# A change to a kernel

A Trainium2 kernel in Tile for eight cores. Each change is traced through the code before it is run; then its result is given, and at the end why.

## The inputs

From the reference program:

~~~python
D_MODEL = 1024
BATCH = 1
SEQ = 2048
DEPTH = 2
CHUNK = 64
PLE_DIM = 256
N_A = DEPTH // 2
N_B = DEPTH - N_A
POOL_WINDOWS = (2, 4, 8, 16)
N_POOL_GROUPS = len(POOL_WINDOWS)
POOL_GROUP_DIM = D_MODEL // N_POOL_GROUPS
POOL_WMAX = max(POOL_WINDOWS)
SB_HEADS = 16
SB_HEAD_DIM = D_MODEL // SB_HEADS
SB_SCALE = SB_HEAD_DIM ** -0.5
Q_BLOCK = 128
EPS = 1e-6
kernel_name = "yoco_pool_stickbreaking_hybrid"
_drawn_inputs = setup_float32
def setup_float32(seed: int = 0) -> dict:
    key = jax.random.key(0)
    ks = jax.random.split(key, 20)
    D, C = D_MODEL, POOL_GROUP_DIM
    f32 = jnp.float32
    def nrm(k, shape, fan_in, gain=1.0):
        return jax.random.normal(k, shape, f32) * (gain * fan_in ** -0.5)
    def gain(k, shape):
        return 1.0 + 0.05 * jax.random.normal(k, shape, f32)
    return {
        "x": jax.random.normal(ks[0], (BATCH, SEQ, D), f32),
        "p": jax.random.normal(ks[1], (DEPTH, BATCH, SEQ, PLE_DIM), f32),
        "a_norm": gain(ks[2], (N_A, D)),
        "a_w_in": nrm(ks[3], (N_A, D, 2 * D), D),
        "a_w_group": nrm(ks[4], (N_A, N_POOL_GROUPS, C, C), C),
        "a_scale": gain(ks[5], (N_A, D)),
        "a_w_out": nrm(ks[6], (N_A, D, D), D, 0.5),
        "kv_norm": gain(ks[7], (D,)),
        "w_kv": nrm(ks[8], (D, 2 * D), D),
        "k_norm": gain(ks[9], (SB_HEAD_DIM,)),
        "b_norm": gain(ks[10], (N_B, D)),
        "b_w_in": nrm(ks[11], (N_B, D, 2 * D), D),
        "b_q_norm": gain(ks[12], (N_B, SB_HEAD_DIM)),
        "b_w_out": nrm(ks[13], (N_B, D, D), D, 0.5),
        "ple_w": nrm(ks[14], (DEPTH, PLE_DIM, D), PLE_DIM, 0.5),
        "ple_gate_w": nrm(ks[15], (DEPTH, D, D), D),
    }
def setup_float32(seed=0):
    import zlib
    import numpy as np
    out = dict(_drawn_inputs(seed))
    spreads = {}
    factors = {'a_norm': 3.169,
     'a_scale': 4.426,
     'kv_norm': 6.002,
     'k_norm': 8.0,
     'b_norm': 5.954,
     'b_q_norm': 8.0}
    for name, (base, spread) in spreads.items():
        noise = np.random.default_rng([zlib.crc32(name.encode()), seed]).standard_normal(out[name].shape)
        drawn = base * np.exp(spread * noise) if base else spread * noise
        out[name] = __import__('jax').numpy.asarray(drawn.astype(out[name].dtype))
    for name, factor in factors.items():
        out[name] = (out[name] * factor).astype(out[name].dtype)
    return out
def setup_inputs():
    return {k: jnp.asarray(v).astype(jnp.bfloat16) for k, v in setup_float32(0).items()}
~~~

## The kernel

This version passes the check below.

~~~python
import numpy as np
import ml_dtypes
import concourse.bass as bass
import concourse.tile as tile
from concourse import mybir
from contextlib import ExitStack
F32 = mybir.dt.float32
BF16 = mybir.dt.bfloat16
F16 = mybir.dt.float16
I32 = mybir.dt.int32
ACT = mybir.ActivationFunctionType
ALU = mybir.AluOpType
AX = mybir.AxisListType
PSUM = bass.MemoryType.PSUM
D = 1024
KT = 8
EPS = 1e-6
NC = 8
GROUPS = [list(range(8))]
WINDOWS = (2, 4, 8, 16)
def input_shard_spec() -> dict[str, tuple]:
    return {}
SEG = 64
ORD = (0, 4, 1, 5, 2, 6, 3, 7)
def _band_tables():
    t = np.arange(128)[None, :]
    s = np.arange(128)[:, None]
    k = np.arange(16)[:, None]
    th = np.arange(16)[None, :]
    def one(first, segs):
        size = 128 // segs
        main = np.zeros((128, 4, 128), np.float32)
        halo = np.zeros((32, 4, segs, 16), np.float32)
        out = np.zeros((128, 640), np.float32)
        for g, w in enumerate(WINDOWS):
            cnt = np.minimum(t + 1, w) if first else np.full_like(t, w)
            main[:, g] = np.where((s <= t) & (s > t - w) & (s // size == t // size), 1.0 / cnt, 0.0) - (s == t)
            if not first:
                for x in range(segs):
                    lo = 16 * (x + 2 - segs)
                    halo[lo:lo + 16, g, x] = np.where(k - 16 > th - w, 1.0 / w, 0.0)
        out[:, 0:512] = main.reshape(128, 512)
        out[:32, 512:512 + 64 * segs] = halo.reshape(32, 64 * segs)
        return out
    return np.concatenate([one(c == 0, 1) for c in range(NC)] + [one(False, 2)], axis=0)
def _const_table():
    ident = np.eye(128, dtype=np.float32)
    flip = ident[::-1].copy()
    swap = np.roll(ident, SEG, axis=0)
    flip64 = flip @ swap
    p = np.arange(128)[:, None]
    c = np.arange(128)[None, :]
    mask = np.where(c <= p, -1e30, 0.0)
    step = np.where(p == c + 1, 1.0, 0.0) - ident
    ones = np.where(p == 0, 1.0, 0.0) + 0.0 * c
    edge = np.where((p == 0) & (c == 127), 1.0, 0.0)
    bf = np.concatenate([mask, swap @ mask, ident], axis=1).astype(ml_dtypes.bfloat16).view(np.uint16)
    hf = np.concatenate([ident, flip, flip64, swap, step, ones, edge, swap @ step, swap @ ones, swap @ edge],
                        axis=1).astype(np.float16).view(np.uint16)
    return np.concatenate([bf, hf], axis=1).view(ml_dtypes.bfloat16)
def kernel(tc: tile.TileContext, ins: dict, outs: list) -> None:
    nc = tc.nc
    out = outs[0]
    bands_d = nc.inline_tensor(_band_tables().astype(np.float16), name="bands")
    const_d = nc.inline_tensor(_const_table(), name="consts")
    pid = nc.sync.partition_id()
    outer, stage_a = ExitStack(), ExitStack()
    def pool(es, name, bufs, **kw):
        return es.enter_context(tc.tile_pool(name=name, bufs=bufs, **kw))
    cp = pool(outer, "const", 1)
    kp = pool(outer, "keep", 1)
    sp = pool(outer, "small", 2)
    b1p = pool(outer, "b1", 2)
    bk = pool(outer, "b1keep", 1)
    psB = pool(outer, "psB", 2, space=PSUM)
    wa = pool(stage_a, "wA", 1)
    aa = pool(stage_a, "actA", 1)
    psA = pool(stage_a, "psA", 3, space=PSUM)
    consts = cp.tile([128, 13 * 128], BF16, name="consts_sb")
    nc.scalar.dma_start(out=consts[:, 256:512], in_=const_d[:, 256:512])
    ident = consts[:, 256:384]
    masks = [consts[:, 128 * n:128 * n + 128] for n in range(2)]
    (ident16, flip16, flip64, swap16, step16, ones16, edge16, step16s, ones16s, edge16s) = [
        consts[:, 128 * n:128 * n + 128].bitcast(F16) for n in range(3, 13)]
    band_sb = [cp.tile([128, 640], F16, name=f"band{h}") for h in range(2)]
    grow = cp.tile([32, 128], BF16, name="grow")
    hrow = cp.tile([2, 128], BF16, name="hrow")
    for n, src in enumerate([ins["a_norm"][0, :], ins["a_scale"][0, :], ins["b_norm"][0, :], ins["kv_norm"][:]]):
        nc.scalar.dma_start(out=grow[8 * n:8 * n + 8, :], in_=src.rearrange("(kt p) -> kt p", p=128))
    x_sb = [aa.tile([128, D], BF16, name=f"x{h}") for h in range(2)]
    xh_sb = [aa.tile([128, D], BF16, name=f"xo{h}", tag=f"sg{h}") for h in range(2)]
    half = cp.tile([128, 8], F32, name="half")
    nc.gpsimd.memset(half[:], -0.5)
    warm = cp.tile([128, 1], F32, name="warm")
    nc.vector.memset(warm[:], 0.0)
    nc.scalar.activation(warm[:], warm[:], ACT.Sigmoid)
    for h in range(2):
        for q in range(1, 4):
            nc.gpsimd.memset(xh_sb[h][32 * q:32 * q + 32, :], 0.0)
    def rows(dst, src, h):
        if h == 0:
            nc.sync.dma_start(out=dst[:, :], in_=src[bass.ds(pid * 128, 128), :])
        else:
            for x in range(2):
                nc.sync.dma_start(out=dst[64 * x:64 * x + 64, :], in_=src[bass.ds(pid * 64 + 1024 + 512 * x, 64), :])
    def load_x(h):
        rows(x_sb[h], ins["x"][0], h)
        if h == 0:
            prev = (pid + 15) % 16
            nc.sync.dma_start(out=xh_sb[h][0:32, :], in_=ins["x"][0, bass.ds(prev * 128 + 96, 32), :])
        else:
            for x in range(2):
                nc.sync.dma_start(out=xh_sb[h][16 * x:16 * x + 16, :],
                                  in_=ins["x"][0, bass.ds(pid * 64 + 1008 + 512 * x, 16), :])
    def load_w(p_, src, cols, name, splits=1, after=None):
        w = p_.tile([128, src.shape[0] // 128, cols], BF16, tag=name, name=name)
        v = src.rearrange("(kt p) n -> p kt n", p=128)
        step = cols // splits
        for s in range(splits):
            ld = nc.sync.dma_start(out=w[:, :, s * step:(s + 1) * step], in_=v[:, :, s * step:(s + 1) * step])
            if after is not None:
                tc.add_manual_dep(ld.ins, after.ins.name,
                                  mybir.DependencyInfo(mybir.DependencyClass.Sync, mybir.DependencyReason.DATA),
                                  reason="load behind the exchange")
        return w
    load_x(0)
    nc.sync.dma_start(out=band_sb[0][:], in_=bands_d[bass.ds(pid * 128, 128), :])
    w_in = wa.tile([128, KT, 2048], BF16, name="w_in")
    w_in_v = ins["a_w_in"][0].rearrange("(kt p) n -> p kt n", p=128)
    for s in range(4):
        nc.sync.dma_start(out=w_in[:, :, s * 512:(s + 1) * 512], in_=w_in_v[:, :, s * 512:(s + 1) * 512])
        if s == 0:
            load_x(1)
            nc.sync.dma_start(out=band_sb[1][:], in_=bands_d[1024:1152, :])
    w_grp = wa.tile([128, 4, 2, 256], BF16, name="w_grp")
    nc.sync.dma_start(out=w_grp[:], in_=ins["a_w_group"][0].rearrange("g (ct p) d -> p g ct d", p=128))
    w_out = load_w(wa, ins["a_w_out"][0], D, "w_out", 2)
    p_sb = []
    for h in range(2):
        pt = aa.tile([128, 256], BF16, name=f"p0{h}")
        rows(pt, ins["p"][0, 0], h)
        p_sb.append(pt)
    for n, src in enumerate([ins["k_norm"].rearrange("(o h p) -> o h p", o=1, h=1),
                             ins["b_q_norm"].rearrange("o (h p) -> o h p", h=1)]):
        nc.sync.dma_start(out=hrow[n:n + 1, :].rearrange("o (h p) -> o h p", h=2), in_=src.to_broadcast([1, 2, 64]))
    ple0 = load_w(wa, ins["ple_w"][0], D, "ple0")
    gate0 = load_w(wa, ins["ple_gate_w"][0], D, "gate0", 2)
    nc.sync.dma_start(out=consts[:, 512:], in_=const_d[:, 512:])
    nc.sync.dma_start(out=consts[:, 0:256], in_=const_d[:, 0:256])
    w4r = bk.tile([128, KT, 512], BF16, name="w4r", tag="kv")
    w4 = kp.tile([128, KT, 512], F16, name="w4")
    for n, (src, off) in enumerate([
        (ins["b_w_in"][0], 0), (ins["w_kv"], 0), (ins["w_kv"], 1024), (ins["b_w_in"][0], 1024),
    ]):
        v = src.rearrange("(kt p) n -> p kt n", p=128)
        nc.sync.dma_start(out=w4r[:, :, n * 128:(n + 1) * 128], in_=v[:, :, bass.ds(pid * 128 + off, 128)])
    ple1 = load_w(kp, ins["ple_w"][1], D, "ple1")
    p1_sb = []
    for h in range(2):
        pt = kp.tile([128, 256], BF16, name=f"p1{h}")
        rows(pt, ins["p"][1, 0], h)
        p1_sb.append(pt)
    zeros = cp.tile([128, 1], F32, name="zeros")
    nc.gpsimd.memset(zeros[:], 0.0)
    gps0 = psA.tile([128, 1024], BF16, tag="d0", name="gT")
    nc.tensor.transpose(gps0[:, 0:32], grow[:], ident[0:32, 0:32])
    gains = cp.tile([128, 32], F32, name="gains")
    nc.vector.tensor_copy(gains[:], gps0[:, 0:32])
    a_norm, a_scale = gains[:, 0:8], gains[:, 8:16]
    def rsqrt(ss, n, inv, tag):
        v = sp.tile([128, n], F32, name="rs_v", tag=f"{tag}v")
        nc.vector.tensor_scalar(v[:], ss, inv, EPS, op0=ALU.mult, op1=ALU.add)
        y = sp.tile([128, n], I32, name="rs_y", tag=f"{tag}y")
        nc.vector.tensor_scalar(y[:], v[:].bitcast(I32), -0.5, float(0x5F3759DF), op0=ALU.mult, op1=ALU.add)
        yf = y[:].bitcast(F32)
        t = sp.tile([128, n], F32, name="rs_t", tag=f"{tag}t")
        for _ in range(2):
            nc.vector.scalar_tensor_tensor(t[:], yf, -0.5, v[:], op0=ALU.mult, op1=ALU.mult)
            nc.vector.tensor_tensor(t[:], t[:], yf, op=ALU.mult)
            nc.vector.scalar_tensor_tensor(yf, t[:], 1.5, yf, op0=ALU.add, op1=ALU.mult)
        return yf
    def transposes(src, perm, dst_ps, n=KT):
        for kt in range(n):
            nc.tensor.transpose(dst_ps[:, kt * 128:(kt + 1) * 128], src[:, kt * 128:(kt + 1) * 128], perm)
    class Stream:
        def __init__(self, act, ps, sfx):
            self.act, self.ps, self.sfx = act, ps, sfx
            self.n = 0
        def sb(self, shape, dtype, tag, name=None):
            self.n += 1
            return self.act.tile(shape, dtype, tag=f"{tag}{self.sfx}", name=f"{name or tag}{self.sfx}_{self.n}")
        def d(self, dtype=F32):
            self.n += 1
            return self.ps.tile([128, 512 if dtype == F32 else 1024], dtype, tag=f"d{self.sfx}",
                                name=f"d{self.sfx}_{self.n}")
    def phase_a(h, S):
        stat = cp.tile([128, 2], F32, name=f"statA{h}")
        nc.vector.memset(stat[:], 1.0)
        junk = S.sb([128, D], BF16, "xab")
        junk2 = S.sb([128, D], BF16, "hn")
        nc.vector.tensor_tensor_reduce(junk[:], x_sb[h][:], x_sb[h][:], 1.0, 0.0, ALU.mult, ALU.add, stat[:, 0:1])
        nc.scalar.activation(junk2[0:32, :], xh_sb[h][0:32, :], ACT.Square, accum_out=stat[0:32, 1:2])
        rA = rsqrt(stat[:], 2, 1.0 / D, f"rA{h}")
        segs = 1 + h
        hw = 640 + 64 * segs
        bs = S.sb([128, 768], F16, "xs")
        nc.vector.tensor_scalar(bs[:, 0:512], band_sb[h][:, 0:512], rA[:, 0:1], None, op0=ALU.mult)
        nc.vector.tensor_scalar(bs[:, 640:hw], band_sb[h][:, 512:hw - 128], rA[:, 1:2], None, op0=ALU.mult)
        nc.vector.tensor_scalar(bs[:, 512:640], ident16, rA[:, 0:1], None, op0=ALU.mult)
        yield "stat"
        hpT = S.sb([128, KT, 512], F16, "hpT")
        for kt in range(KT):
            ps = S.d()
            nc.tensor.matmul(ps[:], lhsT=x_sb[h][:, kt * 128:(kt + 1) * 128], rhs=bs[:, 0:512],
                             start=True, stop=False, skip_group_check=True)
            nc.tensor.matmul(ps[:].rearrange("p (g t) -> p g t", g=4 * segs)[:, :, 0:16],
                             lhsT=xh_sb[h][:, kt * 128:(kt + 1) * 128],
                             rhs=bs[:, 640:hw].rearrange("p (g t) -> p g t", g=4 * segs),
                             start=False, stop=True, skip_group_check=True)
            if kt % 2:
                nc.scalar.activation(hpT[:, kt, :], ps[:], ACT.Copy, scale=a_norm[:, kt:kt + 1])
            else:
                nc.vector.tensor_scalar(hpT[:, kt, :], ps[:], a_norm[:, kt:kt + 1], None, op0=ALU.mult)
        yield "pool"
        hT = S.sb([128, KT, 128], F16, "hT")
        for q in range(2):
            tps = S.d()
            for kt in range(4 * q, 4 * q + 4):
                nc.tensor.matmul(tps[:, (kt % 4) * 128:(kt % 4) * 128 + 128], lhsT=x_sb[h][:, kt * 128:(kt + 1) * 128],
                                 rhs=bs[:, 512:640], start=True, stop=True)
            nc.vector.tensor_tensor(hT[:, 4 * q:4 * q + 4, :], tps[:].rearrange("p (a b) -> p a b", a=4),
                                    a_norm[:, 4 * q:4 * q + 4].unsqueeze(2).to_broadcast([128, 4, 128]), op=ALU.mult)
        yield "h"
        pooT = S.sb([128, KT, 128], F16, "pooT")
        for half in range(2):
            ps = S.d()
            for c in range(4):
                ct = half * 4 + c
                for kt in range(KT):
                    nc.tensor.matmul(ps[:, c * 128:(c + 1) * 128], lhsT=w_in[:, kt, ct * 128:(ct + 1) * 128],
                                     rhs=hpT[:, kt, (ct // 2) * 128:(ct // 2 + 1) * 128],
                                     start=kt == 0, stop=kt == KT - 1)
            nc.scalar.copy(pooT[:, half * 4:half * 4 + 4, :].rearrange("p a b -> p (a b)"), ps[:])
            yield f"u{half}"
        zs = S.sb([128, KT, 128], F16, "zs")
        for half in range(2):
            ps = S.d()
            for c in range(4):
                ct = half * 4 + c
                for kt in range(KT):
                    nc.tensor.matmul(ps[:, c * 128:(c + 1) * 128],
                                     lhsT=w_in[:, kt, 1024 + ct * 128:1024 + (ct + 1) * 128],
                                     rhs=hT[:, kt, :], start=kt == 0, stop=kt == KT - 1)
            zsl = zs[:, half * 4:half * 4 + 4, :]
            nc.scalar.activation(zsl.rearrange("p a b -> p (a b)"), ps[:], ACT.Sigmoid)
            for c in range(4):
                ct = half * 4 + c
                nc.vector.scalar_tensor_tensor(zs[:, ct, :], ps[:, c * 128:(c + 1) * 128],
                                               a_scale[:, ct:ct + 1], zs[:, ct, :], op0=ALU.mult, op1=ALU.mult)
            yield f"z{half}"
        yT = S.sb([128, KT, 128], F16, "hT")
        for half in range(2):
            ps = S.d()
            for c in range(4):
                dt_ = half * 4 + c
                g, dd = dt_ // 2, dt_ % 2
                for ct in range(2):
                    nc.tensor.matmul(ps[:, c * 128:(c + 1) * 128], lhsT=w_grp[:, g, ct, dd * 128:(dd + 1) * 128],
                                     rhs=pooT[:, 2 * g + ct, :], start=ct == 0, stop=ct == 1)
            nc.vector.tensor_tensor(yT[:, half * 4:half * 4 + 4, :].rearrange("p a b -> p (a b)"), ps[:],
                                    zs[:, half * 4:half * 4 + 4, :].rearrange("p a b -> p (a b)"), op=ALU.mult)
        yield "g"
        xa = S.sb([128, D], F32, "xa")
        xab = S.sb([128, D], BF16, "xab")
        for n in range(2):
            sl = slice(n * 512, (n + 1) * 512)
            ps = S.d()
            for kt in range(KT):
                nc.tensor.matmul(ps[:], lhsT=yT[:, kt, :], rhs=w_out[:, kt, sl], start=kt == 0, stop=kt == KT - 1)
            nc.vector.tensor_tensor(xa[:, sl], ps[:], x_sb[h][:, sl], op=ALU.add)
            nc.scalar.copy(xab[:, sl], xa[:, sl])
            yield f"o{n}"
        pps = S.d(BF16)
        transposes(p_sb[h], ident, pps, 2)
        pT = S.sb([128, 2, 128], BF16, "pT")
        nc.scalar.copy(pT[:].rearrange("p a b -> p (a b)"), pps[:, 0:256])
        tps = S.d(BF16)
        transposes(xab, ident, tps)
        xaT = S.sb([128, KT, 128], BF16, "pooT")
        flat = xaT[:].rearrange("p a b -> p (a b)")
        nc.vector.tensor_copy(flat[:, 0:512], tps[:, 0:512])
        nc.scalar.copy(flat[:, 512:1024], tps[:, 512:1024])
        yield "t"
        x1 = x1s[h] = kp.tile([128, D], F32, name=f"x1{h}")
        st = sp.tile([128, 2], F32, name=f"st{h}", tag=f"st{h}")
        junk = S.sb([128, D], BF16, "xab")
        for n in range(2):
            sl = slice(n * 512, (n + 1) * 512)
            gps = S.d()
            for kt in range(KT):
                nc.tensor.matmul(gps[:], lhsT=xaT[:, kt, :], rhs=gate0[:, kt, sl], start=kt == 0, stop=kt == KT - 1)
            sg = S.sb([128, 512], F32, "sg")
            nc.scalar.activation(sg[:], gps[:], ACT.Sigmoid)
            lps = S.d()
            for kt in range(2):
                nc.tensor.matmul(lps[:], lhsT=pT[:, kt, :], rhs=ple0[:, kt, sl], start=kt == 0, stop=kt == 1)
            nc.vector.tensor_tensor(sg[:], lps[:], sg[:], op=ALU.mult)
            nc.vector.tensor_tensor(x1[:, sl], xa[:, sl], sg[:], op=ALU.add)
            nc.scalar.activation(junk[:, sl], x1[:, sl], ACT.Square, accum_out=st[:, n:n + 1])
            yield f"G{n}"
        nc.vector.tensor_tensor(st[:, 0:1], st[:, 0:1], st[:, 1:2], op=ALU.add)
        r1 = rsqrt(st[:, 0:1], 1, 1.0 / D, f"r1{h}")
        yield "r"
        xn = S.sb([128, D], F16, "hn")
        tps = S.d(F16)
        xs = xss[h] = kp.tile([128, D], F16, name=f"xs{h}")
        for n in range(2):
            nc.vector.tensor_scalar(xn[:, n * 512:(n + 1) * 512], x1[:, n * 512:(n + 1) * 512], r1[:, 0:1], None,
                                    op0=ALU.mult)
        yield "n"
        for n in range(2):
            sl = slice(n * 512, (n + 1) * 512)
            transposes(xn[:, sl], flip16, tps[:, sl], 4)
            (nc.scalar.copy, nc.vector.tensor_copy)[n](xs[:, sl], tps[:, sl])
        yield "x"
    def exchange(dst, src, pattern, kind):
        with tc.collective(replica_groups=GROUPS, shared_outs=[dst], sems=1) as cc:
            (recv,) = cc.sems
            inc = cc.remote_dma_broadcast_einops(dst, src, remote_sem=recv, **{kind: pattern})
            cc.wait_inc(recv, inc, acquire=[dst], expected_ns=6500)
    for n in range(4):
        for kt in range(KT):
            gi = 16 if n in (0, 3) else 24
            nc.gpsimd.tensor_scalar(w4[:, kt, n * 128:(n + 1) * 128], w4r[:, kt, n * 128:(n + 1) * 128],
                                    gains[:, gi + kt:gi + kt + 1], 1.0, op0=ALU.mult, op1=ALU.mult)
    kvz = bk.tile([128, 3, 16, 128], F16, name="kv", tag="kv")
    kT, vv, zz = kvz[:, 0], kvz[:, 1], kvz[:, 2]
    qp = bk.tile([128, 16, 2, 128], F16, name="qp")
    qkn = [bk.tile([128, 2, 3, 128], F16, name=f"qkn{n}") for n in range(2)]
    for n in range(2):
        nc.gpsimd.memset(qkn[n][:], 0.0)
    xall = [kp.tile([128, 8, D], F16, name="xall0", tag="xall0"), None]
    x1s, xss = [None, None], [None, None]
    def rsqrt_ops(eng, ss, n, inv, tag):
        v = sp.tile([128, n], F32, name="rs_v", tag=f"{tag}v")
        y = sp.tile([128, n], I32, name="rs_y", tag=f"{tag}y")
        t = sp.tile([128, n], F32, name="rs_t", tag=f"{tag}t")
        yf = y[:].bitcast(F32)
        if eng is nc.gpsimd:
            return [
                lambda: eng.tensor_scalar(v[:], ss, inv, EPS, op0=ALU.mult, op1=ALU.add),
                lambda: eng.tensor_tensor(yf, v[:], half[:, 0:n], op=ALU.pow),
            ], yf
        ops = [
            lambda: eng.tensor_scalar(v[:], ss, inv, EPS, op0=ALU.mult, op1=ALU.add),
            lambda: eng.tensor_scalar(y[:], v[:].bitcast(I32), -0.5, float(0x5F3759DF), op0=ALU.mult, op1=ALU.add),
        ]
        for _ in range(2):
            ops += [
                lambda: eng.scalar_tensor_tensor(t[:], yf, -0.5, v[:], op0=ALU.mult, op1=ALU.mult),
                lambda: eng.tensor_tensor(t[:], t[:], yf, op=ALU.mult),
                lambda: eng.scalar_tensor_tensor(yf, t[:], 1.5, yf, op0=ALU.add, op1=ALU.mult),
            ]
        return ops, yf
    class B1:
        def __init__(self, g):
            self.g = g
            self.raw = b1p.tile([128, 2, 256], F32, name=f"raw{g}", tag="raw")
            self.sq = b1p.tile([128, 2, 256], F32, name=f"sq{g}", tag="sq", bufs=1)
            self.ps, self.sgz = [None, None], [None, None]
        def mm(self, a, part):
            i = 2 * self.g + a
            if part == 0:
                self.ps[a] = psB.tile([128, 512], F32, tag="d", name=f"b{self.g}{a}")
            for kt in range(4 * part, 4 * part + 4):
                if i < 8:
                    lhsT = xall[0][:, i, kt * 128:(kt + 1) * 128]
                else:
                    lhsT = self.rows[a][:, kt * 128:(kt + 1) * 128]
                self.last = nc.tensor.matmul(self.ps[a][:], lhsT=lhsT,
                                             rhs=w4[:, kt, :], start=kt == 0, stop=kt == KT - 1)
        def pack(self, a):
            i = 2 * self.g + a
            r, c = 2 * (i % 4), 64 if i < 12 else 0
            self.rows = getattr(self, "rows", {})
            self.rows[a] = pa.tile([128, D], F16, name=f"rows{i}", tag="rows", bufs=2)
            nc.gpsimd.tensor_copy(self.rows[a][:].rearrange("p (k r c) -> p k r c", k=KT, r=2),
                                  xall[1][:, r:r + 2, :].rearrange("p r (k c) -> p k r c", k=KT)[:, :, :, c:c + 64])
        def evac(self, a, eng):
            ps, slot = self.ps[a], 15 - 2 * self.g - a
            nc.scalar.copy(self.raw[:, a, :], ps[:, 0:256])
            if eng is nc.vector:
                nc.scalar.activation(self.sq[:, a, :], ps[:, 0:256], ACT.Square)
            nc.scalar.copy(kvz[:, 1:3, slot, :], ps[:, 256:512].rearrange("p (b c) -> p b c", b=2))
            self.sgz[a] = b1p.tile([128, 128], F32, name=f"sgz{self.g}{a}", tag="sgz")
            nc.scalar.activation(self.sgz[a][:], ps[:, 384:512], ACT.Sigmoid)
        def spread(self, a, eng):
            slot, raw = 15 - 2 * self.g - a, self.raw[:, a, :]
            if eng is not nc.vector:
                eng.tensor_tensor(self.sq[:, a, :], raw, raw, op=ALU.mult)
            (nc.gpsimd if self.g > 2 else eng).tensor_tensor(zz[:, slot, :], zz[:, slot, :], self.sgz[a][:], op=ALU.mult)
        def chain(self, eng):
            ssum = sp.tile([128, 8], F32, name=f"ssum{self.g}", tag="ssum")
            ops, rr = rsqrt_ops(eng, ssum[:], 8, 1.0 / 64, "rq")
            self.rr = rr.rearrange("p (a g) -> p a g", a=2)
            return [lambda: nc.vector.tensor_reduce(ssum[:], self.sq[:].rearrange("p a (g d) -> p (a g) d", d=64),
                                                    axis=AX.X, op=ALU.add)] + ops
        def norm(self, eng):
            qk = qkn[self.g % 2]
            for a in range(2):
                flat = qk[:, a].rearrange("p b c -> p (b c)")
                eng.tensor_tensor(
                    flat.rearrange("p (g d) -> p g d", d=64)[:, 0:4:3, :],
                    self.raw[:, a, 0:128].rearrange("p (g d) -> p g d", d=64),
                    self.rr[:, a, 0:2].unsqueeze(2).to_broadcast([128, 2, 64]), op=ALU.mult)
                eng.tensor_tensor(
                    qk[:, a, 2, :].rearrange("p (g d) -> p g d", d=64),
                    self.raw[:, a, 128:256].rearrange("p (g d) -> p g d", d=64),
                    self.rr[:, a, 2:4].unsqueeze(2).to_broadcast([128, 2, 64]), op=ALU.mult)
        def transpose(self):
            self.tps = psB.tile([128, 1024], F16, tag="d", name=f"bt{self.g}")
            for a in range(2):
                for w in range(3):
                    nc.tensor.transpose(self.tps[:, (a * 4 + w) * 128:(a * 4 + w + 1) * 128],
                                        qkn[self.g % 2][:, a, w, :], swap16 if w == 2 and self.g > 3 else ident16)
        def diff(self):
            self.dps = psT.tile([128, 512], F32, tag="t", name=f"dv{self.g}")
            for a in range(2):
                slot, o = 15 - 2 * self.g - a, self.dps[:, (1 - a) * 128:(2 - a) * 128]
                nc.tensor.matmul(o, lhsT=step16 if slot > 7 else step16s, rhs=vv[:, slot, :], start=a == 0, stop=slot == 15,
                                 skip_group_check=True)
                if slot < 15:
                    nc.tensor.matmul(o, lhsT=edge16 if slot > 6 else edge16s, rhs=vv[:, slot + 1, :], start=False, stop=True,
                                     skip_group_check=True)
        def keep_diff(self):
            lo = 14 - 2 * self.g
            nc.scalar.copy(dv[:, lo:lo + 2, :].rearrange("p a b -> p (a b)"), self.dps[:, 0:256])
        def place(self):
            t4 = self.tps[:].rearrange("p (a w t) -> p a w t", a=2, w=4)
            for a in range(2):
                slot = 15 - 2 * self.g - a
                nc.scalar.copy(qp[:, slot], t4[:, a, 0:2, :])
                self.placed = nc.scalar.activation(kT[:, slot, :], t4[:, a, 2, :], ACT.Copy, scale=gqk[:])
        def project_now(self):
            for a in range(2):
                self.mm(a, 0)
                self.mm(a, 1)
                self.evac(a, nc.vector)
                self.spread(a, nc.vector)
            self.finish_now(False)
        def finish_now(self, spread=True):
            if spread:
                for a in range(2):
                    self.spread(a, nc.vector)
            for op in self.chain(nc.vector):
                op()
            self.norm(nc.vector)
    S0, S1 = Stream(aa, psA, "0"), Stream(aa, psA, "1")
    hg = cp.tile([128, 2], F32, name="hg")
    gqk = cp.tile([128, 1], F32, name="gqk")
    streams = [phase_a(0, S0), phase_a(1, S1)]
    def run(h, names):
        for name in names.split():
            got = next(streams[h])
            assert got == name, (got, name)
    run(0, "stat pool h u0 u1 z0 z1 g o0 o1 t G0 G1 r n x")
    hps = psB.tile([128, 1024], BF16, tag="d", name="hT_")
    nc.tensor.transpose(hps[:, 0:2], hrow[:], ident[0:2, 0:2])
    nc.vector.tensor_copy(hg[:], hps[:, 0:2])
    nc.vector.tensor_tensor(gqk[:], hg[:, 0:1], hg[:, 1:2], op=ALU.mult)
    exchange(xall[0][:], xss[0][:], "R p f -> S p R f", "repeat")
    run(1, "stat pool h u0 u1 z0 z1 g o0 o1 t G0 G1")
    b1s = [B1(0)]
    b1s[0].project_now()
    with tc.issue_after(b1s[0].last.ins):
        run(1, "r n x")
    xs1 = xss[1]
    stage_a.close()
    rt = dict(reuse_waits="tile")
    bp = pool(outer, "B", 1, **rt)
    pP = pool(outer, "attP", 5, **rt)
    pa = pool(outer, "att", 4, **rt)
    pk = pool(outer, "keeps", 7, **rt)
    fp = pool(outer, "fin", 1, **rt)
    psT = pool(outer, "psT", 2, space=PSUM, **rt)
    psO = pool(outer, "psO", 2, space=PSUM, **rt)
    psL = pool(outer, "psL", 2, space=PSUM, **rt)
    xall[1] = bp.tile([128, 8, D], F16, name="xall1", tag="xall1")
    exchange(xall[1][:], xs1[:], "R p f -> S p R f", "repeat")
    dv = bp.tile([128, 16, 128], F16, name="dv")
    ysends = [bp.tile([128, 8, n], F16, name=f"ys{h}") for h, n in enumerate((128, 64, 64))]
    yrecvs = [bp.tile([128, 8, n], F16, name=f"yr{h}") for h, n in enumerate((128, 64, 64))]
    x1hl = [kp.tile([128, D], BF16, name=f"x1hl{n}", tag=f"xs{n}") for n in range(2)]
    class Final:
        def __init__(self, h):
            self.h = h
            self.pl = fp.tile([128, D], F32, name=f"pl{h}", tag=f"pl{h}")
            self.xb = fp.tile([128, D], F32, name=f"xb{h}", tag="xb")
            self.xab = fp.tile([128, D], BF16, name=f"xab{h}", tag="xab")
            self.xaT = fp.tile([128, KT, 128], BF16, name=f"xaT{h}", tag="xaT")
            self.pT = fp.tile([128, 256], BF16, name=f"pT{h}", tag="pT")
            self.res = [fp.tile([128, 512], BF16, name=f"res{h}{n}", tag=f"res{n}") for n in range(2)]
            self.ps = {}
        def embed(self):
            tps = psT.tile([128, 1024], BF16, tag="t", name="pt")
            transposes(p1_sb[self.h], ident, tps, 2)
            nc.scalar.copy(self.pT[:], tps[:, 0:256])
        def ple(self, n):
            ps = psB.tile([128, 512], F32, tag="d", name=f"ple{self.h}{n}")
            for kt in range(2):
                nc.tensor.matmul(ps[:], lhsT=self.pT[:, kt * 128:(kt + 1) * 128], rhs=ple1[:, kt, n * 512:(n + 1) * 512],
                                 start=kt == 0, stop=kt == 1)
            nc.scalar.copy(self.pl[:, n * 512:(n + 1) * 512], ps[:])
        def mm(self, what, n, k0, k1):
            if k0 == 0:
                self.ps[what, n] = psB.tile([128, 512], F32, tag="d", name=f"{what}{self.h}{n}")
            ps = self.ps[what, n]
            for kt in range(k0, k1):
                if what == "bo":
                    lhsT, rhs = yrecvs[self.h][:, kt, :], b_out
                else:
                    lhsT, rhs = self.xaT[:, kt, :], gate1
                nc.tensor.matmul(ps[:], lhsT=lhsT, rhs=rhs[:, kt, n * 512:(n + 1) * 512],
                                 start=kt == 0, stop=kt == KT - 1)
        def resid(self, n):
            sl = slice(n * 512, (n + 1) * 512)
            nc.vector.tensor_tensor(self.xb[:, sl], self.ps["bo", n][:], x1s[self.h][:, sl], op=ALU.add)
            nc.gpsimd.tensor_copy(self.xab[:, sl], self.xb[:, sl])
        def turn(self, n):
            tps = psT.tile([128, 1024], BF16, tag="t", name="xt")
            transposes(self.xab[:, n * 512:(n + 1) * 512], ident, tps, 4)
            nc.scalar.copy(self.xaT[:, 4 * n:4 * n + 4, :].rearrange("p a b -> p (a b)"), tps[:, 0:512])
        def close(self, n):
            sl = slice(n * 512, (n + 1) * 512)
            eng = nc.gpsimd
            sg = fp.tile([128, 512], F32, name=f"sg{self.h}{n}", tag=f"sg{n}")
            nc.scalar.activation(sg[:], self.ps["gt", n][:], ACT.Sigmoid)
            eng.tensor_tensor(sg[:], self.pl[:, sl], sg[:], op=ALU.mult)
            eng.tensor_tensor(self.res[n][:], self.xb[:, sl], sg[:], op=ALU.add)
        def gather(self):
            h = self.h
            every = kp.tile([128, 2, 8, 512], BF16, name=f"every{h}", tag="xall0")
            ev = [every[:, n] for n in range(2)]
            with tc.collective(replica_groups=GROUPS, shared_outs=[every[:]], sems=2) as cc:
                incs = [cc.remote_dma_broadcast_einops(ev[n], self.res[n][:], remote_sem=cc.sems[n],
                                                       repeat="R p f -> S p R f") for n in range(2)]
                for n in range(2):
                    cc.wait_inc(cc.sems[n], incs[n], acquire=[ev[n]], expected_ns=4000)
            for n in range(2):
                nc.sync.dma_start(out=out[0, h * 1024:(h + 1) * 1024, n * 512:(n + 1) * 512]
                                  .rearrange("(r p) f -> p r f", p=128), in_=ev[n])
    class FinalT:
        def __init__(self, x):
            self.x = x
            self.pl = fp.tile([128, 512], F32, name=f"plT{x}", tag="plT")
            self.xaT = fp.tile([128, D], BF16, name=f"xaTT{x}", tag="xab")[:, 0:512].rearrange("p (a b) -> p a b", a=8)
            self.sg = fp.tile([128, 512], F32, name=f"sgT{x}", tag="sg0")
            self.resT = fp.tile([128, KT, 128], BF16, name=f"resT{x}", tag="xaT")[:, 0:4, :].rearrange(
                "p a (b c) -> p (a b) c", b=2)
            self.rs = fp.tile([128, 2, 256], BF16, name=f"rs{x}", tag="rs")
        def group(self, ps, q, lhs, rhs, start, stop):
            c = ORD[q] * 128
            for n, (w, r) in enumerate(zip(lhs, rhs)):
                nc.tensor.matmul(ps[:, q * 64:q * 64 + 64], lhsT=w[:, c:c + 128], rhs=r, start=start and n == 0,
                                 stop=stop and n == len(lhs) - 1, skip_group_check=True)
        def pre_ple(self):
            ps = psB.tile([128, 512], F32, tag="d", name=f"plT{self.x}_")
            lo = 64 * self.x
            for q in range(8):
                self.group(ps, q, [ple1[:, kt, :] for kt in range(2)],
                           [pT1[:, kt * 128 + lo:kt * 128 + lo + 64] for kt in range(2)], q == 0, True)
            self.plps = ps
        def keep_ple(self, copy):
            copy(self.pl[:], self.plps[:])
        def pre_x(self):
            self.xps = psB.tile([128, 512], F32, tag="d", name=f"xps{self.x}")
            sel = ident[:, 64 * self.x:64 * self.x + 64]
            for q in range(8):
                self.group(self.xps, q, [w[:] for w in x1hl], [sel, sel], q == 0, False)
        def bout(self, q0, q1):
            yr = yrecvs[1 + self.x]
            for q in range(q0, q1):
                self.group(self.xps, q, [b_out[:, kt, :] for kt in range(KT)], [yr[:, kt, :] for kt in range(KT)],
                           False, True)
        def xT(self, half, copy):
            copy(self.xaT[:, 4 * half:4 * half + 4, :].rearrange("p a b -> p (a b)"),
                 self.xps[:, 256 * half:256 * half + 256])
        def gt(self, q0, q1, k0, k1):
            if q0 == 0 and k0 == 0:
                self.gps = psB.tile([128, 512], F32, tag="d", name=f"gps{self.x}")
            for q in range(q0, q1):
                self.group(self.gps, q, [gate1[:, ORD[k], :] for k in range(k0, k1)],
                           [self.xaT[:, k, :] for k in range(k0, k1)], q == 0 and k0 == 0, k1 == KT)
        def sig(self, half):
            sl = slice(256 * half, 256 * half + 256)
            nc.scalar.activation(self.sg[:, sl], self.gps[:, sl], ACT.Sigmoid)
        def close(self, half, eng):
            sl = slice(256 * half, 256 * half + 256)
            eng.tensor_tensor(self.sg[:, sl], self.pl[:, sl], self.sg[:, sl], op=ALU.mult)
            nc.vector.tensor_tensor(self.resT[:, 4 * half:4 * half + 4, :].rearrange("p a b -> p (a b)"),
                                    self.xps[:, sl], self.sg[:, sl], op=ALU.add)
        def outT(self, half):
            tps = psT.tile([128, 1024], BF16, tag="t", name="ot")
            for m in range(2):
                q = 4 * half + 2 * m
                nc.tensor.transpose(tps[:, m * 128:m * 128 + 128],
                                    self.resT[:, q:q + 2, :].rearrange("p a b -> p (a b)"), ident)
            nc.scalar.copy(self.rs[:, half, :], tps[:, 0:256])
        def gather(self):
            base = 1024 + 512 * self.x
            every = kp.tile([128, 2, 8, 256], BF16, name=f"everyT{self.x}", tag="xall0")
            with tc.collective(replica_groups=GROUPS, shared_outs=[every[:]], sems=2) as cc:
                incs = [cc.remote_dma_broadcast_einops(every[:, n], self.rs[:, n, :], remote_sem=cc.sems[n],
                                                       repeat="R p f -> S p R f") for n in range(2)]
                for n in range(2):
                    cc.wait_inc(cc.sems[n], incs[n], acquire=[every[:, n]], expected_ns=2500)
            for n in range(2):
                for nh in range(2):
                    c = nh * 512 + n * 256
                    (nc.sync, (nc.sync, nc.scalar)[self.x])[nh].dma_start(
                        out=out[0, base:base + 512, c:c + 256].rearrange("(r p) f -> p r f", p=64),
                        in_=every[64 * nh:64 * nh + 64, n])
    def split(n, most):
        k = -(-n // most)
        return [n // k + (1 if x < n % k else 0) for x in range(k)]
    class Tile16:
        def __init__(self, i):
            self.i, self.slot, self.nblk = i, 15 - i, i + 1
            self.P, self.ops = [None, None], None
            self.aT = {}
        def logits(self, hd, b0, nb):
            if b0 == 0:
                self.P[hd] = pP.tile([128, 2048], F16, name=f"P{self.i}{hd}", tag="P")
            w, sl = nb * 128, self.slot + b0
            l = psL.tile([128, 512], F32, tag="l", name="l")
            nc.tensor.matmul(l[:, 0:w], lhsT=qp[:, self.slot, hd, :],
                             rhs=kT[:, sl:sl + nb, :].rearrange("p a b -> p (a b)"),
                             start=True, stop=b0 > 0, skip_group_check=True)
            if b0 == 0:
                nc.tensor.matmul(l[:, 0:128], lhsT=ident, rhs=masks[self.i // 8], start=False, stop=True, skip_group_check=True)
            keep = pk.tile([128, 512], F32, tag="keep", name="keep")
            nc.scalar.activation(keep[:, 0:w], l[:, 0:w], ACT.Sigmoid, scale=-0.125)
            return keep
        def scan(self, hd, b0, nb, l):
            w, p0, P = nb * 128, b0 * 128, self.P[hd]
            nc.vector.tensor_tensor_scan(P[:, p0:p0 + w], l[:, 0:w], zeros[:].to_broadcast([128, w]),
                                         1.0 if b0 == 0 else P[:, p0 - 1:p0], op0=ALU.mult, op1=ALU.add)
        def flip(self, hd, done, n):
            late = self.i == 15 and done >= 8 and hd == 1
            tps = (psL if late else psT).tile([128, 1024], F16, tag="l" if late else "t", name="t")
            P, c0 = self.P[hd], done * 128
            for b in range(n):
                nc.tensor.transpose(tps[:, b * 128:(b + 1) * 128], P[:, c0 + b * 128:c0 + (b + 1) * 128], ident16)
            aT = pa.tile([128, 1024], F16, name=f"aT{self.i}{hd}{done}", tag="aT")
            if late and done + n == self.nblk:
                nc.vector.tensor_copy(aT[:, 0:n * 128], tps[:, 0:n * 128])
            else:
                nc.scalar.copy(aT[:, 0:n * 128], tps[:, 0:n * 128])
            self.aT[hd, done] = aT
        def pv(self, hd, done, n):
            if self.ops is None:
                self.ops = psO.tile([128, 128], F32, tag="o", name=f"o{self.i}")[:]
                nc.tensor.matmul(self.ops, lhsT=ones16 if self.i < 8 else ones16s, rhs=vv[:, self.slot, :], start=True, stop=False,
                                 skip_group_check=True)
            aT = self.aT[hd, done]
            for b in range(n):
                nc.tensor.matmul(self.ops[:, hd * 64:hd * 64 + 64], lhsT=aT[:, b * 128:(b + 1) * 128],
                                 rhs=dv[:, self.slot + done + b, hd * 64:hd * 64 + 64],
                                 start=False, stop=done + b == self.nblk - 1, skip_group_check=True)
        def gate(self):
            self.yrow = pa.tile([128, 128], F16, name=f"yrow{self.i}", tag="yrow")
            nc.vector.tensor_tensor(self.yrow[:], self.ops, zz[:, self.slot, :], op=ALU.mult)
        def turn(self):
            self.ty = psT.tile([128, 1024], F16, tag="t", name="ty")
            nc.tensor.transpose(self.ty[:, 0:128], self.yrow[:], flip16 if self.i < 8 else flip64)
        def send(self):
            if self.i < 8:
                nc.scalar.copy(ysends[0][:, self.i, :], self.ty[:, 0:128])
            else:
                r = 2 * (self.i % 4)
                nc.scalar.copy(ysends[self.i // 4 - 1][:, r:r + 2, :].rearrange("p a b -> p (a b)"), self.ty[:, 0:128])
    pieces, start_of = [], {}
    for i in range(16):
        start_of[i] = len(pieces)
        tile_i, parts, done, b0 = Tile16(i), split(i + 1, 4), 0, 0
        for x, nb in enumerate(parts):
            b0 += nb
            end = (done, b0 - done) if x % 2 or x == len(parts) - 1 or i == 15 else None
            for hd in range(2):
                pieces.append((tile_i, hd, b0 - nb, nb, end))
            done = b0 if end else done
    N = len(pieces)
    at = {}
    def later(k, fn, *args):
        at.setdefault(k, []).append((fn, args))
    def place_b1(g, steps, chain0, per, t_step):
        box, eng = [], nc.vector if g < 5 else nc.gpsimd
        def start():
            box.append(B1(g))
            b1s.append(box[0])
        def quarter(x):
            box[0].mm(x // 2, x % 2)
        early = steps[0] - (5 if g > 3 else 0)
        later(early, start)
        if g > 3:
            later(early, lambda: box[0].pack(0))
            later(early + 2, lambda: box[0].pack(1))
        for x, k in enumerate(steps):
            later(k, quarter, x)
            if x % 2:
                later(k + 1, lambda a: box[0].evac(a, eng), x // 2)
                later(k + 2, lambda a: box[0].spread(a, eng), x // 2)
        ops = []
        def chain_step(first):
            if first:
                ops.extend(box[0].chain(eng))
            for _ in range(per if eng is nc.vector else 9):
                if ops:
                    ops.pop(0)()
        k = chain0
        for x in range(0, 9, per if eng is nc.vector else 5):
            later(k, chain_step, x == 0)
            k += 1
        later(k, lambda: box[0].norm(nc.gpsimd))
        later(t_step, lambda: box[0].transpose())
        later(t_step, lambda: box[0].diff())
        later(t_step + 1, lambda: box[0].place())
        later(t_step, lambda: box[0].keep_diff())
    for g in range(1, 3):
        b1s.append(B1(g))
        b1s[g].project_now()
        b1s[g - 1].transpose()
        b1s[g - 1].place()
        b1s[g - 1].diff()
        b1s[g - 1].keep_diff()
    b_out = load_w(bp, ins["b_w_out"][0], D, "b_out", after=b1s[1].placed)
    gate1 = load_w(bp, ins["ple_gate_w"][1], D, "gate1", after=b1s[1].placed)
    later(3, lambda: b1s[2].transpose())
    later(3, lambda: b1s[2].diff())
    later(4, lambda: b1s[2].place())
    later(3, lambda: b1s[2].keep_diff())
    place_b1(3, [0, 1, 2, 4], 6, 3, 11)
    place_b1(4, [5, 6, 7, 8], 11, 2, 18)
    place_b1(5, [10, 12, 14, 16], 20, 1, 28)
    place_b1(6, [20, 22, 24, 26], 31, 1, 38)
    place_b1(7, [29, 31, 33, 35], 44, 1, 54)
    def split_x1():
        nc.gpsimd.tensor_copy(x1hl[0][:], x1s[1][:])
        nc.gpsimd.tensor_tensor(x1hl[1][:], x1s[1][:], x1hl[0][:], op=ALU.subtract)
    def embed():
        tps = psT.tile([128, 1024], BF16, tag="t", name="pt")
        transposes(p1_sb[1], ident, tps, 2)
        nc.scalar.copy(pT1[:], tps[:, 0:256])
    def turn_y(x):
        exchange(yrecvs[x][:], ysends[x][:], "R p S f -> S p R f", "rearrange")
    pT1 = bp.tile([128, 256], BF16, name="pT1")
    later(3, split_x1)
    later(33, embed)
    later(start_of[8] + 9, turn_y, 0)
    later(start_of[12] + 6, turn_y, 1)
    later(N + 5, turn_y, 2)
    fin0 = Final(0)
    k = 36
    for fn in [lambda: fin0.embed(), lambda: fin0.ple(0), lambda: fin0.ple(1)]:
        later(k, fn)
        k += 1
    for n in range(2):
        for q in range(4):
            later(k, fin0.mm, "bo", n, 2 * q, 2 * q + 2)
            k += 1
        later(k + 3, fin0.resid, n)
    for n in range(2):
        later(k + 4, fin0.turn, n)
        k += 1
    for n in range(2):
        for q in range(4):
            later(k + 3, fin0.mm, "gt", n, 2 * q, 2 * q + 2)
            k += 1
        later(k + 3, fin0.close, n)
    later(k + 4, fin0.gather)
    f = FinalT(0)
    k += 1
    later(k, f.pre_ple)
    later(k, f.keep_ple, nc.scalar.copy)
    later(k + 1, f.pre_x)
    for x in range(4):
        later(k + 2 + x, f.bout, 2 * x, 2 * x + 2)
    later(k + 4, f.xT, 0, nc.scalar.copy)
    later(k + 6, f.xT, 1, nc.scalar.copy)
    for x in range(4):
        later(k + 7 + x, f.gt, 2 * x, 2 * x + 2, 0, 8)
    later(k + 12, f.sig, 0)
    later(k + 13, f.sig, 1)
    later(k + 16, f.close, 0, nc.vector)
    later(k + 16, f.close, 1, nc.vector)
    later(k + 17, f.outT, 0)
    later(k + 17, f.outT, 1)
    later(k + 17, f.gather)
    last = FinalT(1)
    later(N - 3, last.pre_ple)
    later(N - 2, last.pre_x)
    k = N + 5
    later(k, last.keep_ple, nc.vector.tensor_copy)
    later(k, last.bout, 0, 8)
    later(k, last.xT, 0, nc.scalar.copy)
    later(k, last.xT, 1, nc.vector.tensor_copy)
    later(k, last.gt, 0, 8, 0, 4)
    later(k, last.gt, 0, 4, 4, 8)
    later(k, last.sig, 0)
    later(k, last.close, 0, nc.vector)
    later(k, last.gt, 4, 8, 4, 8)
    later(k, last.sig, 1)
    later(k, last.outT, 0)
    later(k, last.close, 1, nc.vector)
    later(k, last.outT, 1)
    later(k, last.gather)
    with tc.manual_schedule(engines={mybir.EngineType.PE, mybir.EngineType.Activation, mybir.EngineType.DVE,
                                     mybir.EngineType.Pool}):
        ls = {}
        ahead = 0
        for k in range(-2, N + 12):
            while ahead < min(N, k + 3 + min(4, max(0, k // 8))):
                t, hd, b0, nb, _ = pieces[ahead]
                ls[ahead] = t.logits(hd, b0, nb)
                ahead += 1
            if 0 <= k < N:
                t, hd, b0, nb, end = pieces[k]
                t.scan(hd, b0, nb, ls.pop(k))
                if end is not None:
                    later(k + 1, t.flip, hd, *end)
                    later(k + 3, t.pv, hd, *end)
                    if hd == 1 and sum(end) == t.nblk:
                        g = k + {7: 7, 11: 5, 14: 6, 15: 4}.get(t.i, (5, 7, 9, 9)[t.i // 4])
                        later(g, t.gate)
                        later(g + 1, t.turn)
                        later(g + 1, t.send)
            for fn, args in at.pop(k, []):
                fn(*args)
        assert not at, at
    outer.close()
~~~

## The check

Each version is built for the chip and then run in the instruction-level simulator with its race detector on. The run must end, and the outputs must be finite and agree with the reference within bounds. A version can fail by a data race, a semaphore race, a deadlock, NaN or inf, wrong values, a read of memory that it has not written, or a refusal by the build. The simulator fills memory that was never written with NaN and refuses most reads of bytes that still belong to an earlier tile. Tile gives a tile its slot at its first write; tiles of one tag take their slots in the order in which the code first writes them, while other ready work may be reordered; a deadlock over slots is found when the kernel is built.

## Change 1, to the kernel above

~~~diff
--- before.py
+++ after.py
@@ -96,7 +96,7 @@
     nc.scalar.activation(warm[:], warm[:], ACT.Sigmoid)
     for h in range(2):
         for q in range(1, 4):
-            nc.gpsimd.memset(xh_sb[h][32 * q:32 * q + 32, :], 0.0)
+            (nc.vector, nc.gpsimd)[h].memset(xh_sb[h][32 * q:32 * q + 32, :], 0.0)
     def rows(dst, src, h):
         if h == 0:
             nc.sync.dma_start(out=dst[:, :], in_=src[bass.ds(pid * 128, 128), :])
@@ -162,10 +162,7 @@
         p1_sb.append(pt)
     zeros = cp.tile([128, 1], F32, name="zeros")
     nc.gpsimd.memset(zeros[:], 0.0)
-    gps0 = psA.tile([128, 1024], BF16, tag="d0", name="gT")
-    nc.tensor.transpose(gps0[:, 0:32], grow[:], ident[0:32, 0:32])
     gains = cp.tile([128, 32], F32, name="gains")
-    nc.vector.tensor_copy(gains[:], gps0[:, 0:32])
     a_norm, a_scale = gains[:, 0:8], gains[:, 8:16]
     def rsqrt(ss, n, inv, tag):
         v = sp.tile([128, n], F32, name="rs_v", tag=f"{tag}v")
@@ -179,6 +176,12 @@
             nc.vector.tensor_tensor(t[:], t[:], yf, op=ALU.mult)
             nc.vector.scalar_tensor_tensor(yf, t[:], 1.5, yf, op0=ALU.add, op1=ALU.mult)
         return yf
+    def rsqrt_pow(ss, n, inv, tag):
+        v = sp.tile([128, n], F32, name="rs_v", tag=f"{tag}v")
+        nc.vector.tensor_scalar(v[:], ss, inv, EPS, op0=ALU.mult, op1=ALU.add)
+        y = sp.tile([128, n], F32, name="rs_y", tag=f"{tag}y")
+        nc.gpsimd.tensor_tensor(y[:], v[:], half[:, 0:n], op=ALU.pow)
+        return y[:]
     def transposes(src, perm, dst_ps, n=KT):
         for kt in range(n):
             nc.tensor.transpose(dst_ps[:, kt * 128:(kt + 1) * 128], src[:, kt * 128:(kt + 1) * 128], perm)
@@ -200,7 +203,7 @@
         junk2 = S.sb([128, D], BF16, "hn")
         nc.vector.tensor_tensor_reduce(junk[:], x_sb[h][:], x_sb[h][:], 1.0, 0.0, ALU.mult, ALU.add, stat[:, 0:1])
         nc.scalar.activation(junk2[0:32, :], xh_sb[h][0:32, :], ACT.Square, accum_out=stat[0:32, 1:2])
-        rA = rsqrt(stat[:], 2, 1.0 / D, f"rA{h}")
+        rA = (rsqrt, rsqrt_pow)[h == 0](stat[:], 2, 1.0 / D, f"rA{h}")
         segs = 1 + h
         hw = 640 + 64 * segs
         bs = S.sb([128, 768], F16, "xs")
@@ -463,7 +466,11 @@
         for name in names.split():
             got = next(streams[h])
             assert got == name, (got, name)
-    run(0, "stat pool h u0 u1 z0 z1 g o0 o1 t G0 G1 r n x")
+    run(0, "stat")
+    gps0 = psA.tile([128, 1024], BF16, tag="d0", name="gT")
+    nc.tensor.transpose(gps0[:, 0:32], grow[:], ident[0:32, 0:32])
+    nc.vector.tensor_copy(gains[:], gps0[:, 0:32])
+    run(0, "pool h u0 u1 z0 z1 g o0 o1 t G0 G1 r n x")
     hps = psB.tile([128, 1024], BF16, tag="d", name="hT_")
     nc.tensor.transpose(hps[:, 0:2], hrow[:], ident[0:2, 0:2])
     nc.vector.tensor_copy(hg[:], hps[:, 0:2])
~~~

### Trace

1. The diff in order.
   - Hunk 1: the memset of `xh_sb[0]` partitions 32-127 moves from Pool to VectorE. `xh_sb[1]` stays on Pool.
   - Hunk 2: the allocation of `gps0` (psA tag `d0`), the transpose of `grow`, and the copy into `gains` are removed from their early place. `gains`, `a_norm` and `a_scale` stay declared there.
   - Hunk 3: a new `rsqrt_pow` has a VectorE multiply-add, then a Pool `pow` against `half`. It uses the small-pool tags `rA0v` and `rA0y`, and `y` becomes F32.
   - Hunk 4: `rA` for h=0 uses `rsqrt_pow`; h=1 keeps `rsqrt`.
   - Hunk 5: `run(0, ...)` is split after "stat". The three removed `gps0`/`gains` lines are put between the two parts.

2. Hunk 1. Does the new engine write a legal range? The q=1..3 slices start at partitions 32, 64 and 96, over 1024 BF16 columns in SBUF, and VectorE can write SBUF. `load_x(0)` writes partitions 0-31 by DMA, which is disjoint. The reader is the `lhsT=xh_sb[h][:, kt * 128:(kt + 1) * 128]` matmul, later in code, so Tile records the dependency on the memset. This closes.

3. Hunk 4, the index. `(rsqrt, rsqrt_pow)[h == 0]` for h=0 is index True = 1, giving `rsqrt_pow`; for h=1 it is index 0, giving `rsqrt`. The shapes are `stat[:]` [128,2], n=2, and `half[:, 0:2]` of a [128,8] F32 tile. That is consistent.

4. Hunk 3, operands. `half` is written by `nc.gpsimd.memset(half[:], -0.5)` before any phase. `v` is written by VectorE with `mult` by 1/1024 and `add` of EPS, so it is positive: `stat` is initialised to 1.0 everywhere, and the sums of squares overwrite column 0 and rows 0-31 of column 1. pow(v, -0.5) is then finite. All three operands are in SBUF, which the Trainium skill's GPSIMD page requires by giving that engine no PSUM access. The existing `rsqrt_ops` issues the same `eng.tensor_tensor(yf, v[:], half[:, 0:n], op=ALU.pow)` form on Pool. For h=0, core 0, `xh_sb` rows are rows of the previous block (prev=15), and the halo band is zero there, so the values stay finite. The returned `y[:]` is F32 and serves as `rA[:, 0:1]` and `rA[:, 1:2]`, per-partition scalars. This closes.

5. Hunk 3, tags. `rA0v` and `rA0y` each have a single tile (h=0), and the tag `rA0t` is no longer allocated. No tag is shared with other dtypes. This closes.

6. Hunk 5, PSUM. `gps0` is [128,1024] BF16, one 2 KiB bank, tag `d0`, with 3 buffers. Does "stat" allocate a `d0` tile before it? The body up to `yield "stat"` has only `S.sb` tiles and `statA0`. So `gps0` is still the first `d0` tile, and the pool matmuls take the next ones. Its reader, the tensor_copy, follows at once. No slot cycle arises here.

7. Hunk 5, does "stat" need `gains`? It reads `x_sb`, `xh_sb`, `band_sb`, `ident16`, `half` and its own `stat`, `rs_v` and `rA`. `a_norm` is first read after the yield, in `scale=a_norm[:, kt:kt + 1]` and `a_norm[:, kt:kt + 1]` of the "pool" part, which `run(0, "pool ...")` drives after the copy. Stream 0 is in order, and stream 1 comes later still.

8. Hunk 2, the other readers of `gains`. A third use is the fold of gains into the packed weights, placed right after `def exchange` and before `kvz`:
   `nc.gpsimd.tensor_scalar(w4[:, kt, n * 128:(n + 1) * 128], w4r[...], gains[:, gi + kt:gi + kt + 1], 1.0, ...)`.
   Is it executed at once, or held in a function? It stands at the kernel's own level inside `for n in range(4): for kt in range(KT):`, not in a generator or lambda, so it is emitted when Python reaches it. That is before `streams = [phase_a(0, S0), phase_a(1, S1)]` and before `run(0, "stat")`.

9. The loop by hand. First trip n=0, kt=0: gi=16, it reads `gains[:, 16:17]` and writes `w4[:, 0, 0:128]`. Middle trip n=1, kt=7: gi=24, it reads `gains[:, 31:32]`. Last trip n=3, kt=7: gi=16, it reads `gains[:, 23:24]`. In all, 32 instructions read columns 16 to 31.

10. Who writes columns 16-31 under that name before them? In the old code it was `nc.vector.tensor_copy(gains[:], gps0[:, 0:32])`, directly after the tile() call. After the change that copy is the only writer, and it is traced after the loop. `gains` has its own name in the bufs=1 pool `const`, with no memset and no DMA into it. So at trace time the 32 Pool instructions read a tile that has had no write.

11. Can scheduling put the copy first? Tile derives dependencies from the order in which accesses are traced. A read followed by a write of the same bytes is a write-after-read edge, so the VectorE copy must wait for the 32 Pool reads. The legal order is thus the wrong one on every schedule. A slot is given at first write, so the read also reaches a tile with no slot yet.

12. Does that ordering itself form a cycle? The Pool reads wait for the `w4r` DMAs, issued earlier on sync with no wait on `gains`. The Pool pow is traced later than the loop, and the copy waits for the reads. No cycle results from these edges. Neither does the read need any value that depends on the copy.

13. What the read returns if it gets an address: memory never written, filled with NaN, or another tile's bytes. NaN would pass into `w4`, then into every projection of part B. The read comes first and any NaN output follows from it.

14. Weighing. Hunks 1, 3 and 4 close, and the stream's own use of `a_norm` closes by step 7. The moved copy leaves the `w4` fold reading `gains` before its only writer, on every schedule. Forecast: the first failure is a read of the never-written tile `gains`. NaN and a builder refusal are less likely forms of the same fault.

Verdict before the run: it reads memory that it has not written, or goes out of bounds (chance of passing: 2 in 100).

### Result

The version read memory that it had not written, or went out of bounds.

~~~text
concourse.bass_interp.WorkerFailure: Worker process crashed during simulation: 1 (exit code 1), 2 (exit code 1), 3 (exit code 1), 4 (exit code 1), 5 (exit code 1), 6 (exit code 1), 7 (exit code 1), 8 (exit code 1)
Worker 1 raised RuntimeError: Attempt to read data for sbuf tensor gains_195 (id: 30) accessed memory that's uninitialized
(The other workers' errors are in this exception's `raised`, and on stderr.)
~~~

## Trying a fix

Steps 8 to 11 already found this: `gains_195` is the tile `gains`, read by the 32 Pool instructions that fill `w4`, all emitted before hunk 5's copy. Moving that fold behind the copy supplies the missing order and keeps the copy after "stat", as the change intended.

~~~diff
--- before.py
+++ after.py
@@ -332,9 +332,4 @@
             inc = cc.remote_dma_broadcast_einops(dst, src, remote_sem=recv, **{kind: pattern})
             cc.wait_inc(recv, inc, acquire=[dst], expected_ns=6500)
-    for n in range(4):
-        for kt in range(KT):
-            gi = 16 if n in (0, 3) else 24
-            nc.gpsimd.tensor_scalar(w4[:, kt, n * 128:(n + 1) * 128], w4r[:, kt, n * 128:(n + 1) * 128],
-                                    gains[:, gi + kt:gi + kt + 1], 1.0, op0=ALU.mult, op1=ALU.mult)
     kvz = bk.tile([128, 3, 16, 128], F16, name="kv", tag="kv")
     kT, vv, zz = kvz[:, 0], kvz[:, 1], kvz[:, 2]
@@ -471,4 +466,9 @@
     nc.tensor.transpose(gps0[:, 0:32], grow[:], ident[0:32, 0:32])
     nc.vector.tensor_copy(gains[:], gps0[:, 0:32])
+    for n in range(4):
+        for kt in range(KT):
+            gi = 16 if n in (0, 3) else 24
+            nc.gpsimd.tensor_scalar(w4[:, kt, n * 128:(n + 1) * 128], w4r[:, kt, n * 128:(n + 1) * 128],
+                                    gains[:, gi + kt:gi + kt + 1], 1.0, op0=ALU.mult, op1=ALU.mult)
     run(0, "pool h u0 u1 z0 z1 g o0 o1 t G0 G1 r n x")
     hps = psB.tile([128, 1024], BF16, tag="d", name="hT_")
~~~

Every read of `gains` now follows its copy, and `w4` is still filled before the first projection. The new risk is tag `kv`: `kvz` is declared before the last reads of `w4r`. Its first write comes only in `evac`, after the fold, and a slot is given at first write, so no cycle should arise. No tile is added. A second fault behind the first, in the Pool `pow` for instance, is unlikely. Chance of passing: 92 in 100.

The patched version passed the check.

The pass confirms that the fold behind the copy builds, ends and gives right values, also with `kvz` declared ahead of the last reads of `w4r`; the patched version was not run on a chip. The patch cures the fault and gives up no part of the change. Hunks 1, 3 and 4 passed together with it. The stream set-up, `run(0, "stat")` and the copy could instead move ahead of the loop.

## Why change 1 failed

By Tile's tracking of accesses in traced order, a read traced before the write gets only a write-after-read edge, which keeps the copy behind the read. Before the change the copy stood ahead of the loop, so the fold depended on it.

A chip would be harmed too: by the code, `w4` would be scaled with leftover SBUF bytes instead of `b_norm` and `kv_norm` (not run).

The trace in hindsight. Steps 8 to 11 decided it, and their counts hold on recount.

Step 6 is false in "only `S.sb` tiles and `statA0`": `rsqrt_pow` also allocates `rs_v` and `rs_y` from `sp`. Its conclusion stands, since no `d0` tile precedes `gps0`.

Step 11's "a tile with no slot yet" does not hold for the run: the simulator reported a read of uninitialised memory in an sbuf tensor, so the built program had given it an address.

The first result settles the doubts of steps 13 and 14: the build accepted the kernel, and the read stopped the run before NaN could reach an output. The patched version's pass shows that the steps which closed the other hunks hid no second failure.

To carry over. When the write of a shared tile is moved later in a Tile kernel, list every reader of that tile, including loops at kernel level between the old and new places, and check that each is still traced after the write.
